# A change to a kernel

A Trainium2 kernel in Tile. Each change is traced through the code before it is run; then its result is given, and at the end why.

## The inputs

From the reference program:

~~~python
D_MODEL = 1024
BATCH = 1
SEQ = 256
DEPTH = 2
N_A = DEPTH // 2
N_B = DEPTH - N_A
CONV_W = 3
N_HEADS = 16
HEAD_DIM = D_MODEL // N_HEADS
ATT_DIM = N_HEADS * HEAD_DIM
MOBA_BLOCK = 256
MOBA_TOP_K = 3
Q_CHUNK = 128
N_BUCKETS = 32
MAX_EXACT = N_BUCKETS // 2
REL_MAX_DIST = 128
D_FF = 2816
FFN_CONV_W = 3
EPS = 1e-6
NEG = -1e30
kernel_name = "yoco_shortconv_moba_convglu"
_drawn_inputs = setup_inputs
def setup_inputs(seed: int = 0) -> dict:
    key = jax.random.key(seed)
    ks = jax.random.split(key, 20)
    f32 = jnp.float32
    nrm = lambda k, shape, sc: (jax.random.normal(k, shape, f32) * sc)
    gain = lambda k, shape: 1.0 + 0.05 * jax.random.normal(k, shape, f32)
    return {
        "x": jax.random.normal(ks[0], (BATCH, SEQ, D_MODEL), f32),
        "a_norm": gain(ks[1], (N_A, D_MODEL)),
        "a_w_in": nrm(ks[2], (N_A, D_MODEL, 3 * D_MODEL), D_MODEL ** -0.5),
        "a_conv": nrm(ks[3], (N_A, CONV_W, D_MODEL), CONV_W ** -0.5),
        "a_w_out": nrm(ks[4], (N_A, D_MODEL, D_MODEL), D_MODEL ** -0.5),
        "kv_norm": gain(ks[5], (D_MODEL,)),
        "w_k": nrm(ks[6], (D_MODEL, ATT_DIM), D_MODEL ** -0.5),
        "w_v": nrm(ks[7], (D_MODEL, ATT_DIM), D_MODEL ** -0.5),
        "b_norm": gain(ks[8], (N_B, D_MODEL)),
        "b_w_q": nrm(ks[9], (N_B, D_MODEL, ATT_DIM), D_MODEL ** -0.5),
        "b_w_o": nrm(ks[10], (N_B, ATT_DIM, D_MODEL), ATT_DIM ** -0.5),
        "rel_bias": nrm(ks[11], (N_BUCKETS, N_HEADS), 0.5),
        "f_norm": gain(ks[12], (DEPTH, D_MODEL)),
        "f_w_up": nrm(ks[13], (DEPTH, D_MODEL, 2 * D_FF), D_MODEL ** -0.5),
        "f_conv": nrm(ks[14], (DEPTH, FFN_CONV_W, 2 * D_FF), FFN_CONV_W ** -0.5),
        "f_conv_b": nrm(ks[15], (DEPTH, 2 * D_FF), 0.02),
        "f_w_down": nrm(ks[16], (DEPTH, D_FF, D_MODEL), D_FF ** -0.5),
        "final_norm": gain(ks[17], (D_MODEL,)),
    }
def setup_inputs(seed=0):
    import zlib
    import numpy as np
    out = dict(_drawn_inputs(seed))
    spreads = {}
    factors = {'kv_norm': 5.23, 'b_norm': 8.0, 'f_conv_b': 3.465}
    for name, (base, spread) in spreads.items():
        noise = np.random.default_rng([zlib.crc32(name.encode()), seed]).standard_normal(out[name].shape)
        drawn = base * np.exp(spread * noise) if base else spread * noise
        out[name] = __import__('jax').numpy.asarray(drawn.astype(out[name].dtype))
    for name, factor in factors.items():
        out[name] = (out[name] * factor).astype(out[name].dtype)
    return out
~~~

## The kernel

This version passes the check below.

~~~python
import math
from contextlib import ExitStack
import numpy as np
import concourse.bass as bass
import concourse.tile as tile
from concourse import mybir
from concourse._compat import with_exitstack
from concourse.masks import make_identity
F32 = mybir.dt.float32
F32R = mybir.dt.float32r
I32 = mybir.dt.int32
AF = mybir.ActivationFunctionType
OP = mybir.AluOpType
S = 256
D = 1024
KT = D // 128
NH = 16
FF = 2816
FJ = FF // 128
EPS = 1e-6
NEG = -1e30
N_BUCKETS = 32
MAX_EXACT = 16
REL_MAX_DIST = 128
BIG = 2 * KT * 128
SMALL = KT * 128
P_AN, P_KVN, P_BN, P_FN, P_FIN, P_CONV, P_FCW, P_FCB = 0, 8, 16, 24, 40, 48, 72, 336
P_ALL = 424
OUT_SHAPE = (S, D)
def f32(ap):
    return ap.bitcast(F32)
@with_exitstack
def yoco_kernel(ctx: ExitStack, tc: tile.TileContext, t: dict, out: bass.AP):
    nc = tc.nc
    V, A, G, PE = nc.vector, nc.scalar, nc.gpsimd, nc.tensor
    const = ctx.enter_context(tc.tile_pool(name="const", bufs=1))
    wpool = ctx.enter_context(tc.tile_pool(name="wpool", bufs=1))
    act = ctx.enter_context(tc.tile_pool(name="act", bufs=2))
    tmp = ctx.enter_context(tc.tile_pool(name="tmp", bufs=2))
    dram = ctx.enter_context(tc.tile_pool(name="dram", bufs=1, space=bass.MemoryType.DRAM))
    psum = ctx.enter_context(tc.tile_pool(name="psum", bufs=1, space=bass.MemoryType.PSUM))
    ctx.enter_context(tc.manual_schedule())
    HALVES = (slice(0, 256), slice(256, 512))
    RAW_BUFS = {"B": 3, "S": 3}
    by_tag = {"B": [], "S": []}
    ptr = {"B": [0, 0], "S": [0, 0]}
    class Unit:
        def __init__(self, src, n, slots=(0, 1, 2)):
            self.src, self.n, self.tag = src, n, "B" if n == BIG else "S"
            self.raw = self.hi = self.lo = None
            self.used = False
            mine = by_tag[self.tag]
            self.at = len(mine)
            last = {s: max([u.at for u in mine if u.slot == s], default=-1) for s in slots}
            self.slot = min(slots, key=lambda s: (last[s], s))
            self.prev = mine[last[self.slot]] if last[self.slot] >= 0 else None
            mine.append(self)
        def load(self, part=0, parts=1):
            if self.raw is None:
                self.raw = wpool.tile([128, self.n], F32, name="raw" + self.tag, bufs=RAW_BUFS[self.tag])
            c = slice(part * self.n // parts, (part + 1) * self.n // parts)
            nc.sync.dma_start(self.raw[:, c], self.src[:, c])
        def split_hi(self, part=0, parts=1):
            if self.hi is None:
                self.hi = wpool.tile([128, self.n], F32R, name=f"hi{self.tag}{self.slot}")
            c = slice(part * self.n // parts, (part + 1) * self.n // parts)
            A.activation(self.hi[:, c], self.raw[:, c], AF.Copy)
        def split_lo(self, part=0, parts=1):
            if self.lo is None:
                self.lo = wpool.tile([128, self.n], F32R, name=f"lo{self.tag}{self.slot}")
            c = slice(part * self.n // parts, (part + 1) * self.n // parts)
            V.tensor_sub(self.lo[:, c], self.raw[:, c], f32(self.hi[:, c]))
        def v(self, part, m):
            return part.rearrange("p (a m c) -> p a m c", m=m, c=self.n // (m * KT))
    def hi(tag, part=0, parts=1):
        n = ptr[tag][0]
        if n < len(by_tag[tag]) and (by_tag[tag][n].prev is None or by_tag[tag][n].prev.used):
            by_tag[tag][n].split_hi(part, parts)
            ptr[tag][0] += part == parts - 1
    def lo(tag, part=0, parts=1):
        n = ptr[tag][1]
        if n < len(by_tag[tag]) and by_tag[tag][n].hi is not None:
            by_tag[tag][n].split_lo(part, parts)
            if part == parts - 1:
                ptr[tag][1] += 1
                if n + RAW_BUFS[tag] < len(by_tag[tag]):
                    by_tag[tag][n + RAW_BUFS[tag]].load()
    MC = [Unit(t["w_mc"][j], BIG) for j in range(KT)]
    MB, MO = [], []
    for j in range(KT):
        MB.append(Unit(t["w_mb"][j], SMALL))
        if j >= 3:
            MO += [Unit(t["w_mo"][i], SMALL) for i in ((0, 1) if j == 3 else (j - 2,))]
    MO += [Unit(t["w_mo"][j], SMALL) for j in (KT - 2, KT - 1)]
    UP, DN = [None, None], [None, None]
    UP[0] = [Unit(t["w_up"][0, i], BIG) for i in range(FJ)]
    DN[0] = [Unit(t["w_dn"][0, i], SMALL) for i in range(FJ)]
    heads = [("v", 0), ("v", 1), ("v", 2)] + [("q", j) for j in range(KT)] + [("v", 3)]
    WH = {k: Unit(t["w_v" if k[0] == "v" else "w_qk"][k[1]], BIG, (0, 1)) for k in heads}
    WO = [Unit(t["w_o"][j], SMALL) for j in range(KT)]
    UP[1] = [Unit(t["w_up"][1, i], BIG, (0, 1) if i < 2 else (0, 1, 2)) for i in range(FJ)]
    DN[1] = [Unit(t["w_dn"][1, i], SMALL) for i in range(FJ)]
    ones = const.tile([128, 128], F32, name="ones")
    G.memset(ones, 1.0)
    each = const.tile([128, 192], F32R, name="each")[:, 48:176]
    warm = psum.tile([128, 512], F32, name="misc", bufs=1)
    for _ in range(10):
        PE.matmul(warm[:, :128], ones, ones, start=True, stop=True)
    first = const.tile([128, 1], F32, name="first")
    A.activation(first, ones[:, 0:1], AF.Copy)
    A.activation(each, ones, AF.Copy, scale=1.0 / D)
    xT = act.tile([128, KT, S], F32, name="xres", bufs=1)
    pk = const.tile([128, P_ALL], F32, name="pk")
    nc.scalar.dma_start(pk[:, :P_FCW], t["pk"][:, :P_FCW])
    for q in range(4):
        nc.sync.dma_start(xT[:, 2 * q:2 * q + 2, :], t["xT"][:, 2 * q:2 * q + 2, :])
        MC[0].load(q, 4)
        MB[0].load(q, 4)
    for q in range(4):
        MC[1].load(q, 4)
    MB[1].load()
    MC[2].load()
    for u in by_tag["S"][2:RAW_BUFS["S"]]:
        u.load()
    nc.sync.dma_start(pk[:, P_FCW:], t["pk"][:, P_FCW:])
    rb = tmp.tile([33, NH + 16], F32, name="rb", bufs=1)[:, :NH]
    ident = const.tile([128, 128], F32, name="ident")
    make_identity(nc, ident)
    def par(c, k=0):
        return pk[:, c + k:c + k + 1]
    def mm3(o, wh, wl, xh, xl, start, stop):
        PE.matmul(o, wh, xh, start=start, stop=False, skip_group_check=True)
        PE.matmul(o, wh, xl, start=False, stop=False, skip_group_check=True)
        PE.matmul(o, wl, xh, start=False, stop=stop, skip_group_check=True)
    def up_step(u, o, xh, xl, m, ks=range(KT), first=0, again=False):
        assert u.lo is not None
        wh, wl = u.v(u.hi, m), u.v(u.lo, m)
        for k in ks:
            h, lw = (xh.again, xl.again) if again and k == 0 else (xh[:, k, :], xl[:, k, :])
            for i in range(m):
                mm3(o[:, i, :], wh[:, k, i, :], wl[:, k, i, :], h, lw,
                    start=(k == first and i == 0), stop=(k == KT - 1))
        u.used = ks[-1] == KT - 1
    def down_bank(u, b, acc, hh, hl, first, last):
        for m in (2 * b, 2 * b + 1):
            mm3(acc[b][:, m % 2, :], u.hi[:, m * 128:(m + 1) * 128], u.lo[:, m * 128:(m + 1) * 128],
                hh, hl, start=(first and m % 2 == 0), stop=last)
    def token_bank(u, b, acc, hh, hl, first, last, c=slice(0, 512)):
        tok, f = slice(b // 2 * 128, b // 2 * 128 + 128), slice(b % 2 * 512 + c.start, b % 2 * 512 + c.stop)
        o = acc[b].rearrange("p a s -> p (a s)")[:, c]
        PE.matmul(o, hh[:, tok], u.hi[:, f], start=first, stop=False, skip_group_check=True)
        PE.matmul(o, hh[:, tok], u.lo[:, f], start=False, stop=False, skip_group_check=True)
        PE.matmul(o, hl[:, tok], u.hi[:, f], start=False, stop=last, skip_group_check=True)
    def down_step(u, acc, h, first=False, bank=down_bank):
        assert u.lo is not None
        for b in range(4):
            bank(u, b, acc, *h, first, False)
        u.used = True
    def down_last(u2, acc, h2, bank=down_bank):
        for b in range(4):
            for n in range(2):
                assert u2[n].lo is not None
                bank(u2[n], b, acc, *h2[n], False, n == 1)
        for u in u2:
            u.used = True
    def token_last(us, acc, hs):
        for u in us:
            assert u.lo is not None
        for n, u in enumerate(us):
            for b in (0, 1):
                token_bank(u, b, acc, *hs[n], False, n == len(us) - 1)
        for b in (2, 3):
            for n, u in enumerate(us):
                final = n == len(us) - 1
                if b == 3 and final:
                    for c in HALVES:
                        token_bank(u, b, acc, *hs[n], False, True, c)
                else:
                    token_bank(u, b, acc, *hs[n], False, final)
        for u in us:
            u.used = True
    def acc_bank():
        return psum.tile([128, 2, S], F32, name="acc", bufs=4)
    def up_bank():
        return psum.tile([128, 2, S], F32, name="up", bufs=3)
    def rev(a):
        return a[..., ::-1]
    def same(a):
        return a
    def shifted(pool, name, tag, rows, **kw):
        t = pool.tile([128, rows * S + 64], F32R, name=name, tag=tag, **kw)
        return t[:, 48:48 + rows * S].rearrange("p (k s) -> p k s", s=S)
    class Rows:
        def __init__(self, name, moved):
            t = act.tile([128, (KT + 1) * S + 64], F32R, name=name, tag=name)
            self.again = t[:, 32:32 + S]
            self.rows = t[:, 48 + S:48 + S + KT * S].rearrange("p (k s) -> p k s", s=S)
            self.moved = moved
        def __getitem__(self, i):
            return self.again[:, i[2]] if self.moved and i[1] == 0 else self.rows[i]
    def parts_tiles(moved=False):
        return Rows("xh", moved), Rows("xl", moved)
    def tile_0_again(xh, xl):
        A.activation(xh.again, f32(xh[:, 0, :]), AF.Copy)
        V.tensor_copy(xl.again, f32(xl[:, 0, :]))
    def split_act(src, n):
        h, lw = (tmp.tile([128, 384 + 64], F32R, name="s" + x, tag="z" + x, bufs=4)[:, 16:16 + n]
                 for x in "hl")
        return (h, lw), lambda: A.activation(h, src, AF.Copy), lambda: V.tensor_sub(lw, src, f32(h))
    def scaled_hi(x, gain, ks, xh, order=same):
        for k in ks:
            A.activation(xh[:, k, :], order(x[:, k, :]), AF.Identity, scale=par(gain, k))
    def scaled_lo(x, gain, ks, xh, xl, order=same):
        for k in ks:
            V.scalar_tensor_tensor(xl[:, k, :], order(x[:, k, :]), par(gain, k), f32(xh[:, k, :]),
                                   op0=OP.mult, op1=OP.subtract)
    def squares(x, sq, q):
        A.activation(sq[:, 2 * q:2 * q + 2, :], x[:, 2 * q:2 * q + 2, :], AF.Square)
    def sum_squares(sq, half, order=same):
        f = 4 * half
        V.tensor_add(sq[:, f:f + 2, :], sq[:, f:f + 2, :], sq[:, f + 2:f + 4, :])
        if half:
            V.tensor_add(sq[:, 0:2, :], sq[:, 0:2, :], sq[:, 4:6, :])
            V.tensor_add(sq[:, 2, :], order(sq[:, 0, :]), order(sq[:, 1, :]))
            parts, high, low = split_act(sq[:, 2, :], S)
            high()
            low()
            return parts
    def square_tile():
        return act.tile([128, KT, S], F32, name="sq", tag="oh", bufs=1)
    def boundary(acc, x, gain, order=same, moved=False):
        xh, xl = parts_tiles(moved)
        sq = square_tile()
        for q in range(5):
            if q < 4:
                V.tensor_add(x[:, 2 * q:2 * q + 2, :], acc[q], x[:, 2 * q:2 * q + 2, :])
                scaled_hi(x, gain, (2 * q, 2 * q + 1), xh, order)
            if q:
                scaled_lo(x, gain, (2 * q - 2, 2 * q - 1), xh, xl, order)
                squares(x, sq, q - 1)
        sum_squares(sq, 0)
        lo("B", 0, 2)
        parts = sum_squares(sq, 1, order)
        lo("B", 1, 2)
        return xh, xl, parts
    def rstd_rows(parts, n=0):
        ps = psum.tile([128, 512], F32, name="misc", bufs=1)
        PE.matmul(ps[:, :S], each, parts[0], start=True, stop=False, skip_group_check=True)
        PE.matmul(ps[:, :S], each, parts[1], start=False, stop=True, skip_group_check=True)
        r = act.tile([128, 2, S], F32, name="rr", bufs=1)
        w = tmp.tile([128, 2, S], F32, name="u", bufs=2)
        ms, a, y = w[:, 0, :], w[:, 1, :], r[:, n, :]
        V.tensor_scalar(ms, ps[:, :S], EPS, None, op0=OP.add)
        V.tensor_scalar(y.bitcast(I32), ms.bitcast(I32), -0.5, float(0x5F1FFFF9), op0=OP.mult, op1=OP.add)
        V.tensor_mul(a, y, y)
        V.scalar_tensor_tensor(a, a, -0.703952253, ms, op0=OP.mult, op1=OP.mult)
        V.scalar_tensor_tensor(y, a, 0.703952253 * 2.38924456, y, op0=OP.add, op1=OP.mult)
        V.tensor_mul(a, y, y)
        V.tensor_mul(a, a, ms)
        V.tensor_scalar(ms, a, 0.375, -1.25, op0=OP.mult, op1=OP.add)
        V.tensor_mul(a, ms, a)
        V.scalar_tensor_tensor(y, a, 1.875, y, op0=OP.add, op1=OP.mult)
        return r
    def column(y, c, out):
        V.tensor_tensor_reduce(tmp.tile([128, 128], F32, name="dg", tag="bias"), ident, y[:, c * 128:c * 128 + 128],
                               1.0, 0.0, OP.mult, OP.add, out)
    ext_d = dram.tile([NH, 384], F32, name="ext_d")
    def bias_load():
        nc.sync.dma_start(rb, t["rb"])
        hot = tmp.tile([33, 384], F32, name="hot", tag="sc", bufs=4)
        nc.sync.dma_start(hot, t["hot"])
        return hot
    def bias_table(hot):
        ps = up_bank().rearrange("p a s -> p (a s)")
        PE.matmul(ps[:NH, :384], rb, hot, start=True, stop=True)
        e = tmp.tile([NH, 384], F32, name="ext", tag="pr", bufs=4)
        A.activation(e, ps[:NH, :384], AF.Copy)
        nc.scalar.dma_start(ext_d, e)
    def bias_pair(j):
        b = tmp.tile([128, 2, S], F32, name="bias", tag="bias")
        nc.sync.dma_start(b, bass.AP(tensor=ext_d.tensor, offset=ext_d.offset + 2 * j * 384,
                                     ap=[[1, 128], [384, 2], [1, S]]))
        return b
    def tap(o, u, w, back):
        V.scalar_tensor_tensor(o[:, back:], u[:, :S - back], w, o[:, back:], op0=OP.mult, op1=OP.add)
    mc, mb, z = {}, {}, {}
    xh, xl = parts_tiles()
    mc[0], mb[0] = up_bank(), acc_bank()
    for q in range(4):
        scaled_hi(xT, P_AN, (2 * q, 2 * q + 1), xh)
        scaled_lo(xT, P_AN, (2 * q, 2 * q + 1), xh, xl)
        hi("B", q, 4)
        lo("B", q, 4)
        hi("S", q, 4)
        lo("S", q, 4)
        up_step(MC[0], mc[0], xh, xl, 2, (2 * q, 2 * q + 1))
        up_step(MB[0], mb[0], xh, xl, 1, (2 * q, 2 * q + 1))
    sq = square_tile()
    for q in range(4):
        hi("B", q, 4)
        squares(xT, sq, q)
        lo("B", q, 4)
        if q == 2:
            sum_squares(sq, 0)
    sq = sum_squares(sq, 1)
    tile_0_again(xh, xl)
    hi("S")
    lo("S")
    rr = None
    def mixer_a(j, fill=None):
        w = [par(P_CONV, 3 * j + n) for n in range(3)]
        m = tmp.tile([128, 2, S], F32, name="u", bufs=2)
        V.tensor_mul(m[:, 1, :], mc[j][:, 0, :], rr[:, 1, :])
        V.tensor_mul(m[:, 0, :], mc[j][:, 1, :], m[:, 1, :])
        o = tmp.tile([128, 2, S], F32, name="cv", bufs=2)
        A.activation(o[:, 0, :], m[:, 0, :], AF.Identity, scale=w[2])
        hi("B")
        if fill:
            lo(fill)
        tap(o[:, 0, :], m[:, 0, :], w[1], 1)
        tap(o[:, 0, :], m[:, 0, :], w[0], 2)
        V.tensor_mul(o[:, 1, :], o[:, 0, :], rr[:, 0, :])
        return o[:, 1, :]
    def mixer_b(j, o, fill=None):
        hid = tmp.tile([128, S], F32, name="hid", tag="pr", bufs=4)
        V.tensor_mul(hid, mb[j][:, 0, :], o)
        z[j], zh, zl = split_act(hid, S)
        zh()
        if fill:
            lo(fill)
        zl()
    mc[1] = acc_bank()
    up_step(MC[1], mc[1], xh, xl, 2, range(1, 7), first=1)
    rr = rstd_rows(sq)
    for q in range(4):
        hi("B", q, 4)
        lo("B", q, 4)
    hi("S")
    hi("B")
    up_step(MC[1], mc[1], xh, xl, 2, (0, 7), first=1, again=True)
    mb[1] = acc_bank()
    up_step(MB[1], mb[1], xh, xl, 1)
    mc[2] = up_bank()
    up_step(MC[2], mc[2], xh, xl, 2)
    A.activation(rr[:, 1, :], rr[:, 0, :], AF.Square)
    lo("S")
    mb[2] = psum.tile([128, 512], F32, name="misc", bufs=1).rearrange("p (a s) -> p a s", s=S)
    up_step(MB[2], mb[2], xh, xl, 1)
    for i in range(2):
        o = mixer_a(i, "B")
        hi("S")
        mixer_b(i, o, "S")
    hi("S")
    mc[3] = up_bank()
    up_step(MC[3], mc[3], xh, xl, 2)
    mixer_b(2, mixer_a(2, "S"))
    mb[3] = up_bank()
    up_step(MB[3], mb[3], xh, xl, 1)
    o = mixer_a(3, "B")
    hi("S")
    mixer_b(3, o, "S")
    acc = [acc_bank() for _ in range(4)]
    for i in range(2):
        down_step(MO[i], acc, z[i], first=(i == 0))
        hi("S")
        lo("S")
    for j in range(4, KT):
        mc[j] = up_bank()
        up_step(MC[j], mc[j], xh, xl, 2)
        o = mixer_a(j, "S")
        mb[j] = up_bank()
        up_step(MB[j], mb[j], xh, xl, 1)
        hi("S")
        mixer_b(j, o, "B" if j < KT - 1 else "S")
        if j < KT - 1:
            lo("S")
        if j == KT - 3:
            lo("B")
        down_step(MO[j - 2], acc, z[j - 2])
        hi("S")
        if j == KT - 1:
            lo("S")
    down_last(MO[KT - 2:], acc, [z[KT - 2], z[KT - 1]])
    xh, xl, sq = boundary(acc, xT, P_FN)
    hi("S")
    LAG = 3
    def ffn(layer, xh, xl, sq, bank=down_bank, between=None):
        ub, hd, low = {}, {}, {}
        up, dn = UP[layer], DN[layer]
        def conv(j, last=False):
            c0 = 2 * FJ * layer + j
            cw = [[par(P_FCW, 3 * (c0 + half * FJ) + n) for n in range(3)] for half in range(2)]
            u = tmp.tile([128, 2, S], F32, name="u", bufs=2)
            V.tensor_mul(u, ub[j], rr[:, 0:1, :].to_broadcast([128, 2, S]))
            if j:
                low[j - 1]()
            if not last:
                lo("B")
            o = tmp.tile([128, 2, S], F32, name="cv", bufs=2)
            for half in range(2):
                A.activation(o[:, half, :], u[:, half, :], AF.Identity, scale=cw[half][2],
                             bias=par(P_FCB, c0 + half * FJ))
            hi("B")
            for back in (1, 2):
                for half in range(2):
                    tap(o[:, half, :], u[:, half, :], cw[half][2 - back], back)
            return o
        def gate(j, o, last=False):
            sl = tmp.tile([128, S], F32, name="sl", tag="sc", bufs=4)
            hi("S")
            A.activation(sl, o[:, 0, :], AF.Silu)
            lo("S", 0, 1 + last)
            hid = tmp.tile([128, S], F32, name="hid", tag="pr", bufs=4)
            V.tensor_mul(hid, sl, o[:, 1, :])
            hd[j], zh, low[j] = split_act(hid, S)
            zh()
            if last:
                lo("S", 1, 2)
                low[j]()
        acc = None
        for i in range(FJ):
            ub[i] = up_bank()
            if i == 1:
                up_step(up[1], ub[1], xh, xl, 2, range(0, 4))
                rr = rstd_rows(sq)
                lo("S")
                A.activation(first, ones[:, 0:1], AF.Silu)
                up_step(up[1], ub[1], xh, xl, 2, range(4, 8))
                gate(0, conv(0))
            else:
                up_step(up[i], ub[i], xh, xl, 2)
            last = i == FJ - 1
            if i:
                o = conv(i, last)
                if not last:
                    gate(i, o)
            if i == 0 and between:
                between()
            if i >= LAG:
                if i == LAG:
                    acc = [acc_bank() for _ in range(4)]
                down_step(dn[i - LAG], acc, hd[i - LAG], first=(i == LAG), bank=bank)
            if last:
                gate(i, o, True)
            elif i == FJ - 2:
                hi("S")
                lo("S")
            if i == 0:
                hi("B")
        if bank is token_bank:
            token_last(dn[FJ - 3:], acc, [hd[j] for j in range(FJ - 3, FJ)])
        else:
            down_step(dn[FJ - 3], acc, hd[FJ - 3])
            down_last(dn[FJ - 2:], acc, [hd[FJ - 2], hd[FJ - 1]])
        return acc
    acc = ffn(0, xh, xl, sq)
    hot = bias_load()
    xvh, xvl, sq = boundary(acc, xT, P_KVN, rev)
    xqh, xql = parts_tiles()
    vs = wpool.tile([128, 2, D], F32, name="vs", tag="hiB2")
    oh = None
    ol = shifted(act, "ol", "ol", KT, bufs=1)
    vb, qb, qs, sb, pr, pt, ps_, ob, bias = {}, {}, {}, {}, {}, {}, {}, {}, {}
    rr, ycol = None, tmp.tile([128, 8], F32, name="nw")
    def v_step(n, ks=range(KT)):
        u = WH["v", n]
        assert u.lo is not None
        wh, wl = u.v(u.hi, 1), u.v(u.lo, 1)
        for k in ks:
            for c in range(2):
                tok = slice(c * 128, (c + 1) * 128)
                o = vb[n][:, c, :]
                PE.matmul(o, xvh[:, k, tok], wh[:, k, 0, :], start=(k == 0 and c == 0), stop=False,
                          skip_group_check=True)
                PE.matmul(o, xvh[:, k, tok], wl[:, k, 0, :], start=False, stop=False, skip_group_check=True)
                PE.matmul(o, xvl[:, k, tok], wh[:, k, 0, :], start=False, stop=(k == KT - 1),
                          skip_group_check=True)
        u.used = ks[-1] == KT - 1
    def v_out(n):
        cols = slice(n * 256, (n + 1) * 256)
        A.activation(vs[:, 0, cols], vb[n][:, 0, :], AF.Identity, scale=ycol[:, 0:1])
        V.tensor_scalar(vs[:, 1, cols], vb[n][:, 1, :], ycol[:, 1:2], None, op0=OP.mult)
    def qk_step(j, ks=range(KT)):
        u = WH["q", j]
        assert u.lo is not None
        wh, wl = u.v(u.hi, 2), u.v(u.lo, 2)
        for k in ks:
            mm3(qb[j][:, 0, :], wh[:, k, 0, :], wl[:, k, 0, :], xqh[:, k, :], xql[:, k, :],
                start=(k == 0), stop=(k == KT - 1))
            mm3(qb[j][:, 1, :], wh[:, k, 1, :], wl[:, k, 1, :], xvh[:, k, :], xvl[:, k, :],
                start=False, stop=(k == KT - 1))
        u.used = ks[-1] == KT - 1
    def qk_out(j):
        qs[j] = tmp.tile([128, 2, S], F32, name="u", bufs=2)
        V.tensor_mul(qs[j], qb[j], rr)
    PAIRS = ((0, 1), (2, 3))
    CHUNKS = ((0, slice(0, 256), slice(0, 256)), (1, slice(256, 384), slice(0, 128)))
    def flat(bank):
        return bank.rearrange("p a s -> p (a s)")
    def score_place(h, n):
        p, e = h // 2, h % 2
        return (e, slice(p * 256, p * 256 + 256)) if n == 0 else (2 + e, slice(p * 128, p * 128 + 128))
    def place(h, n):
        return (h // 2, slice(h % 2 * 256, h % 2 * 256 + 256)) if n == 0 else (2, slice(h * 128, h * 128 + 128))
    def scores(g):
        a, b, c = (flat(acc_bank()) for _ in range(3))
        sb[g] = [a, b, psum.tile([128, 512], F32, name="misc", bufs=1), c]
        for n, tok, ks in ((0, slice(128, 256), slice(0, 256)), (1, slice(0, 128), slice(128, 256))):
            for p in range(2):
                q = qs[2 * g + p]
                for e in range(2):
                    i, cols = score_place(2 * p + e, n)
                    d = slice(e * 64, (e + 1) * 64)
                    PE.matmul(sb[g][i][:, cols], q[d, 0, tok], q[d, 1, ks], start=(p == 0), stop=True,
                              skip_group_check=True)
    def softmax(g, p):
        st = tmp.tile([128, 16], F32, name="st", bufs=4)
        sc, mine = {}, {}
        for h in PAIRS[p]:
            sc[h] = tmp.tile([128, 384], F32, name="sc", tag="sc", bufs=4)
            pr[g, h] = tmp.tile([128, 384], F32, name="pr", tag="pr", bufs=4)
            for n, cols, bc in CHUNKS:
                b, at = score_place(h, n)
                mine[h, n] = h % 2 * 2 + n
                V.tensor_tensor_reduce(sc[h][:, cols], sb[g][b][:, at], bias[2 * g + p][:, h % 2, bc], 1.0, 3.0e38,
                                       OP.add, OP.min, st[:, mine[h, n]:mine[h, n] + 1])
        def exps():
            for h in PAIRS[p]:
                for n, cols, _ in CHUNKS:
                    i = mine[h, n]
                    A.activation(pr[g, h][:, cols], sc[h][:, cols], AF.Exp, scale=-1.0, bias=st[:, i:i + 1],
                                 accum_out=st[:, 4 + i:5 + i])
        def finish():
            V.reciprocal(st[:, 8:12], st[:, 4:8])
            for h in PAIRS[p]:
                for n, cols, _ in CHUNKS:
                    i = mine[h, n]
                    V.tensor_scalar(pr[g, h][:, cols], pr[g, h][:, cols], st[:, 8 + i:9 + i], None, op0=OP.mult)
        return exps, finish
    def transposes(g, banks):
        pt[g] = banks
        for p in range(2):
            for h in PAIRS[p]:
                b, at = place(h, 0)
                PE.transpose(banks[b][:, at.start:at.start + 128], pr[g, h][:, 256:384], ident)
                PE.transpose(banks[b][:, at.start + 128:at.stop], pr[g, h][:, 128:256], ident)
        for h in range(4):
            PE.transpose(banks[2][:, place(h, 1)[1]], pr[g, h][:, 0:128], ident)
    def pt_out(g):
        ps_[g] = [tmp.tile([128, 512], F32, name="pT", tag=tag, bufs=4) for tag in ("zh", "zh", "zl")]
        A.activation(ps_[g][0], pt[g][0], AF.Copy)
        V.tensor_copy(ps_[g][1], pt[g][1])
        A.activation(ps_[g][2], pt[g][2], AF.Copy)
    def pv(g, bank):
        o = ob[g] = bank()
        for p in range(2):
            for c, q in ((1, slice(0, 256)), (0, slice(128, 256))):
                for e in range(2):
                    f = (2 * g + p) * 128 + e * 64
                    b, cols = place(2 * p + e, 1 - c)
                    PE.matmul(o[e * 64:e * 64 + 64, p, q], vs[:, c, f:f + 64], ps_[g][b][:, cols],
                              start=(p == 0 and c == 1), stop=(c == 0), skip_group_check=True)
    def o_out(g):
        j = slice(2 * g, 2 * g + 2)
        A.activation(oh[:, j, :], ob[g], AF.Copy)
        V.tensor_sub(ol[:, j, :], ob[g], f32(oh[:, j, :]))
    class Held:
        used = False
    next(u for u in UP[1] if u.slot == 2).prev = Held
    fin = {}
    exps = {}
    def group(g):
        if g:
            transposes(g - 1, [flat(acc_bank()) for _ in range(3)])
        qk_out(2 * g + 1)
        if g:
            pt_out(g - 1)
        scores(g)
        if g:
            pv(g - 1, up_bank)
        hi("B")
        for p in range(2):
            exps[p], fin[p] = softmax(g, p)
        exps[0]()
        if g:
            A.activation(oh[:, 2 * g - 2:2 * g, :], ob[g - 1], AF.Copy)
        exps[1]()
        lo("B")
        if g:
            V.tensor_sub(ol[:, 2 * g - 2:2 * g, :], ob[g - 1], f32(oh[:, 2 * g - 2:2 * g, :]))
        fin[0]()
    for kind, n in heads:
        if kind == "v":
            vb[n] = acc_bank() if n < 3 else up_bank()
            if n == 1:
                v_step(1, range(0, 4))
                bias_table(hot)
                rr = rstd_rows(sq, 1)
                for c in range(2):
                    column(rr[:, 1, :], c, ycol[:, c:c + 1])
                v_step(1, range(4, 8))
                oh = shifted(act, "oh", "oh", KT, bufs=1)
            elif n == 2:
                v_step(2)
                A.activation(rr[:, 0, :], rev(rr[:, 1, :]), AF.Copy, scale=-0.125)
                for j in range(2):
                    bias[j] = bias_pair(j)
            else:
                v_step(n)
            if n == 0:
                scaled_hi(xT, P_BN, range(0, 6), xqh)
                hi("B")
                scaled_hi(xT, P_BN, range(6, 8), xqh)
                lo("B")
            elif n == 1:
                scaled_lo(xT, P_BN, range(0, 4), xqh, xql)
                hi("B")
                lo("B")
                scaled_lo(xT, P_BN, range(4, 8), xqh, xql)
                v_out(0)
            elif n == 2:
                hi("B")
                lo("B")
                v_out(1)
                v_out(2)
                A.activation(first, ones[:, 0:1], AF.Exp)
            else:
                v_out(3)
        else:
            qb[n] = up_bank()
            qk_step(n)
            if n % 2:
                group(n // 2)
                for j in (n + 1, n + 2):
                    if j < KT:
                        bias[j] = bias_pair(j)
            else:
                qk_out(n)
                if n:
                    fin[1]()
                hi("B")
                lo("B")
                if n:
                    hi("S")
                    lo("S")
    fin[1]()
    def wo(j):
        down_step(WO[j], acc, (oh[:, j, :], ol[:, j, :]), first=(j == 0))
        if j < 5:
            hi("S")
            lo("S")
    acc = [acc_bank() for _ in range(4)]
    wo(0)
    wo(1)
    transposes(3, [flat(up_bank()), flat(up_bank()), psum.tile([128, 512], F32, name="misc", bufs=1)])
    pt_out(3)
    hi("B")
    lo("B")
    wo(2)
    pv(3, up_bank)
    o_out(3)
    Held.used = True
    for j in range(3, KT - 2):
        wo(j)
        if j == 3:
            hi("B")
    down_last(WO[KT - 2:], acc, [(oh[:, j, :], ol[:, j, :]) for j in (KT - 2, KT - 1)])
    xh, xl, sq = boundary(acc, xT, P_FN + KT, moved=True)
    hi("S")
    xt = act.tile([128, 4, 512], F32, name="xt", tag="ol", bufs=1)
    gb = act.tile([128, D], F32, name="gb", tag="xl")
    y = act.tile([128, 4, 512], F32, name="y", tag="xh")
    nc.sync.dma_start(gb, t["gf"].to_broadcast([128, D]))
    def turn():
        for b in range(4):
            ps = acc_bank().rearrange("p a s -> p (a s)")
            for m in range(4):
                k = b % 2 * 4 + m
                PE.transpose(ps[:, m * 128:(m + 1) * 128], xT[:, k, b // 2 * 128:b // 2 * 128 + 128], ident)
            A.activation(xt[:, b, :], ps, AF.Copy)
    acc = ffn(1, xh, xl, sq, token_bank, turn)
    w = tmp.tile([128, 16], F32, name="nl", bufs=1)
    def gain(b):
        return gb[:, b % 2 * 512:b % 2 * 512 + 512]
    def total(b, n, c=slice(0, 512)):
        V.tensor_add(xt[:, b, c], acc[b].rearrange("p a s -> p (a s)")[:, c], xt[:, b, c])
        A.activation(tmp.tile([128, 512], F32, name="junk", tag="u")[:, c], xt[:, b, c], AF.Square,
                     scale=D ** -0.5, accum_out=w[:, n:n + 1])
    def gained(b, c=slice(0, 512)):
        V.tensor_mul(y[:, b, c], xt[:, b, c], gain(b)[:, c])
    def rstd(n, last, r):
        G.tensor_add(w[:, r:r + 1], w[:, last:last + 1], w[:, n:n + 1])
        G.tensor_tensor(w[:, r:r + 1], w[:, r:r + 1], w[:, 7:8], op=OP.pow)
    def give(b, eng, c=slice(0, 512)):
        f = b % 2 * 512
        eng.dma_start(out[b // 2 * 128:b // 2 * 128 + 128, f + c.start:f + c.stop], y[:, b, c])
    G.memset(w[:, 7:8], -0.5)
    total(0, 0)
    G.tensor_scalar(w[:, 0:1], w[:, 0:1], EPS, None, op0=OP.add)
    total(1, 1)
    rstd(0, 1, 2)
    gained(0)
    gained(1)
    total(2, 3)
    G.tensor_scalar(w[:, 3:4], w[:, 3:4], EPS, None, op0=OP.add)
    gained(2)
    for b in (0, 1):
        A.activation(y[:, b, :], y[:, b, :], AF.Identity, scale=w[:, 2:3])
        give(b, nc.sync)
    for n, c in enumerate(HALVES):
        total(3, 4 + n, c)
    G.tensor_scalar(w[:, 3:4], w[:, 4:5], w[:, 3:4], None, op0=OP.add)
    rstd(3, 5, 6)
    gained(3)
    r = w[:, 6:7]
    A.activation(y[:, 2, HALVES[0]], y[:, 2, HALVES[0]], AF.Identity, scale=r)
    V.tensor_scalar(y[:, 3, :], y[:, 3, :], r, None, op0=OP.mult)
    give(3, nc.sync)
    V.tensor_scalar(y[:, 2, HALVES[1]], y[:, 2, HALVES[1]], r, None, op0=OP.mult)
    give(2, nc.scalar)
def _buckets():
    n = np.arange(S)
    large = MAX_EXACT + (np.log(np.maximum(n, 1).astype(np.float32) / np.float32(MAX_EXACT))
                         / np.float32(math.log(REL_MAX_DIST / MAX_EXACT))
                         * np.float32(N_BUCKETS - MAX_EXACT)).astype(np.int32)
    return np.where(n < MAX_EXACT, n, np.minimum(large, N_BUCKETS - 1))
def _hot():
    b = _buckets()
    h = np.zeros((33, 384), np.float32)
    for i in range(384):
        d = min(i - 127, S - 1)
        h[b[d] if d >= 0 else 32, i] = -1.0
    return h
def _lay_out(i):
    a = {k: np.asarray(v) for k, v in i.items()}
    c = np.ascontiguousarray
    kpc = lambda w: w.reshape(KT, 128, -1)
    cols = lambda v: v.reshape(-1, 128).T
    r = {}
    r["xT"] = c(a["x"][0].T.reshape(KT, 128, S).transpose(1, 0, 2))
    win = kpc(a["a_w_in"][0]).reshape(KT, 128, 3, KT, 128)
    r["w_mc"] = c(win[:, :, 1:3].transpose(3, 1, 0, 2, 4)).reshape(KT, 128, BIG)
    r["w_mb"] = c(win[:, :, 0].transpose(2, 1, 0, 3)).reshape(KT, 128, SMALL)
    r["w_mo"] = c(a["a_w_out"][0].reshape(KT, 128, D))
    up = a["f_w_up"].reshape(2, KT, 128, 2, FJ, 128)
    r["w_up"] = c(up.transpose(0, 4, 2, 1, 3, 5)).reshape(2, FJ, 128, BIG)
    r["w_dn"] = c(a["f_w_down"].reshape(2, FJ, 128, D))
    r["w_v"] = c(kpc(a["w_v"]).reshape(KT, 128, 4, 256).transpose(2, 1, 0, 3)).reshape(4, 128, BIG)
    qk = np.stack([kpc(a["b_w_q"][0]).reshape(KT, 128, KT, 128), kpc(a["w_k"]).reshape(KT, 128, KT, 128)], 3)
    r["w_qk"] = c(qk.transpose(2, 1, 0, 3, 4)).reshape(KT, 128, BIG)
    r["w_o"] = c(a["b_w_o"][0].reshape(KT, 128, D))
    r["pk"] = c(np.concatenate([
        cols(a["a_norm"][0]), cols(a["kv_norm"]), cols(a["b_norm"][0]),
        cols(a["f_norm"].reshape(-1)), cols(a["final_norm"]),
        a["a_conv"][0].reshape(3, KT, 128).transpose(2, 1, 0).reshape(128, -1),
        a["f_conv"].reshape(2, 3, 2 * FJ, 128).transpose(3, 0, 2, 1).reshape(128, -1),
        a["f_conv_b"].reshape(4 * FJ, 128).T], 1))
    r["gf"] = c(a["final_norm"].reshape(1, D))
    r["rb"] = c(np.concatenate([a["rel_bias"], np.full((1, NH), NEG, np.float32)], 0))
    r["hot"] = _hot()
    return r
def kernel(**inputs):
    import concourse.bacc as _bacc
    from concourse.bass_utils import run_bass_kernel_spmd as _run
    arrays = _lay_out(inputs)
    nc = _bacc.Bacc("TRN2", target_bir_lowering=False, num_devices=1, dynamic_dma_scratch_size=2048)
    t = {n: nc.dram_tensor(n, v.shape, mybir.dt.from_np(v.dtype), kind="ExternalInput").ap()
         for n, v in arrays.items()}
    out = nc.dram_tensor("out", OUT_SHAPE, F32, kind="ExternalOutput").ap()
    with tile.TileContext(nc) as tc:
        yoco_kernel(tc, t, out)
    r = _run(nc, [arrays], core_ids=[0])
    return np.asarray(r.results[0]["out"]).reshape(1, S, D)
~~~

## The check

Each version is built for the chip and then run in the instruction-level simulator with its race detector on. The run must end, and the outputs must be finite and agree with the reference within bounds. A version can fail by a data race, a semaphore race, a deadlock, NaN or inf, wrong values, a read of memory that it has not written, or a refusal by the build. The simulator fills memory that was never written with NaN and refuses most reads of bytes that still belong to an earlier tile. Tile gives a tile its slot at its first write; tiles of one tag take their slots in the order in which the code first writes them, while other ready work may be reordered; a deadlock over slots is found when the kernel is built. The race detector takes semaphore waits and drains, with what follows from them, as order. Queue order serves between TensorE's matmuls and transposes, except in the row-tile case below; on another engine it does not order a compute instruction's write after an earlier compute instruction's read, whatever the distance. It also counts as data races, when nothing orders them, two engines on one PSUM bank and 32-partition quadrant, reads included; two matmuls from different row tiles of one tiling mode into one bank and quadrant; and two Pool instructions in which different Q7 cores both read or both write the same 16 partitions, the cores being counted from each operand's start partition. A wait on an engine's compute instruction covers its earlier compute instructions. Most reads of SBUF or PSUM bytes last written under another tensor's name are refused, padding included.

## Change 1, to the kernel above

~~~diff
--- before.py
+++ after.py
@@ -330,14 +330,16 @@
             lo(fill)
         zl()
     mc[1] = acc_bank()
-    up_step(MC[1], mc[1], xh, xl, 2, range(1, 7), first=1)
-    rr = rstd_rows(sq)
+    up_step(MC[1], mc[1], xh, xl, 2, range(1, 8), first=1)
     for q in range(4):
+        if q == 2:
+            rr = rstd_rows(sq)
         hi("B", q, 4)
         lo("B", q, 4)
     hi("S")
     hi("B")
-    up_step(MC[1], mc[1], xh, xl, 2, (0, 7), first=1, again=True)
+    up_step(MC[1], mc[1], xh, xl, 2, (0,), first=1, again=True)
+    MC[1].used = True
     mb[1] = acc_bank()
     up_step(MB[1], mb[1], xh, xl, 1)
     mc[2] = up_bank()
@@ -596,8 +598,6 @@
                 v_step(1, range(0, 4))
                 bias_table(hot)
                 rr = rstd_rows(sq, 1)
-                for c in range(2):
-                    column(rr[:, 1, :], c, ycol[:, c:c + 1])
                 v_step(1, range(4, 8))
                 oh = shifted(act, "oh", "oh", KT, bufs=1)
             elif n == 2:
@@ -617,12 +617,13 @@
                 hi("B")
                 lo("B")
                 scaled_lo(xT, P_BN, range(4, 8), xqh, xql)
-                v_out(0)
             elif n == 2:
                 hi("B")
                 lo("B")
-                v_out(1)
-                v_out(2)
+                for c in range(2):
+                    column(rr[:, 1, :], c, ycol[:, c:c + 1])
+                for i in range(3):
+                    v_out(i)
                 A.activation(first, ones[:, 0:1], AF.Exp)
             else:
                 v_out(3)
~~~

### Trace

1. The hunks in order.
- Hunk 1a: the first `up_step(MC[1], ...)` covers k = 1..7 instead of 1..6. It touches bank `mc[1]` (tag `acc`) and the flag `MC[1].used`.
- Hunk 1b: `rstd_rows(sq)` moves into the split loop at q == 2. It touches PSUM `misc`, tag `rr` (bufs 1) and tag `u` (bufs 2).
- Hunk 1c: the second `up_step(MC[1])` covers only k = 0, then `MC[1].used = True` is set by hand.
- Hunk 2: the two `column(...)` calls leave n == 1. They touch tag `bias` (tile `dg`) and `ycol`.
- Hunk 3: `v_out(0)` leaves n == 1. At n == 2 the columns and `v_out(0..2)` follow the two `bias_pair` calls. This touches `vs` (tag `hiB2`), `vb[0..2]` (tag `acc`) and tag `bias`.

2. The flag `used` in hunk 1a. `up_step` ends with `u.used = ks[-1] == KT - 1`. With `range(1, 7)`, 6 == 7 is False. With `range(1, 8)`, 7 == 7 is True, so `MC[1].used` is now True while its k = 0 matmuls are not yet written. Does any `hi` act on that?

3. Slots of the B units. `slot = min(slots, key=(last[s], s))` gives MC[0] slot 0, MC[1] slot 1, MC[2] slot 2, MC[3] slot 0 with prev MC[0], and MC[4] slot 1 with prev MC[1]. The pointer `ptr["B"][0]` runs as follows.
- The first loop splits MC[0], pointer 1.
- The squares loop splits MC[1], pointer 2.
- The changed loop splits MC[2], pointer 3.
- The single `hi("B")` before the second `up_step` takes MC[3]. Its prev MC[0] is used (last ks (6, 7)), so it splits and the pointer becomes 4.

No further `hi("B")` stands between that call and the k = 0 step, so MC[4] is not split into `hiB1` early. The question of step 2 closes on the call count.

4. The flag after hunk 1c. The step with ks = (0,) sets `used` to 0 == 7, False, and `MC[1].used = True` restores it. The next `hi("B")` is in `mixer_a(0, "B")`, and it takes MC[4] as before, after all reads of MC[1] are written.

5. Accumulation in `mc[1]`. `start=(k == first and i == 0)` with first = 1 fires once, at k = 1, i = 0. Columns 256..511 (i = 1) find their bits cleared and overwrite, which is the first idiom given in the Trainium skill, PSUM — Partial Sum Buffer. k = 0 has start False and adds, reading `xh.again`, `xl.again` written by `tile_0_again` earlier. All eight k appear once.

The difference is that `stop=True` now falls at k = 7, before the k = 0 matmuls, and the final matmul carries stop False. The same page states that `last_mm` has no observable effect and the bits stay set. Each call in `mm3` passes `skip_group_check=True`. The `misc` matmuls of `rstd_rows` clear another bank. The sum is unchanged.

6. `rstd_rows` at q == 2. Its input `sq` is the pair from `sum_squares(sq, 1)`, written before. `r` and `w` are first written in this call, and `misc` was last held by `warm`. The first use of `rr` is `A.activation(rr[:, 1, :], rr[:, 0, :], AF.Square)`, later in program order. Its VectorE neighbours are now `lo("B", 1, 4)` and `lo("B", 2, 4)`, which touch `loB2` and raw tiles only. Its two matmuls wait on nothing that is written later. No cycle arises here.

7. `ycol` and `rr` in hunks 2 and 3. `column` reads `rr[:, 1, :]`, written by `rstd_rows(sq, 1)` at n == 1. `v_out(i)` reads `ycol[:, 0:1]` and `ycol[:, 1:2]` after both columns in program order. The data edges hold.

8. Tag `acc`, 4 slots. `vb[0]`, `vb[1]`, `vb[2]` take three slots and are now all held until n == 2. `bias_table` uses `up_bank()` and `rstd_rows` uses `misc`. The next `acc_bank()` calls are in `scores(0)`. Three of four slots suffice while v runs.

9. Tag `bias`. The pool is `tmp` with `bufs=2`, and neither `name="dg", tag="bias"` nor `name="bias", tag="bias"` overrides it, so there are two slots of 2048 bytes per partition. The first writes in the passing order are:
- dg0 and dg1 at n == 1, each written by one instruction and never read, so each is released at once;
- `bias[0]` and `bias[1]` at n == 2, which take the two freed slots;
- `bias[2]` and `bias[3]` after `group(0)`, once the softmax has read the first pair.

The first writes in the new order are `bias[0]` and `bias[1]` in the `elif n == 2` block with `v_step(2)`, then dg0 and dg1 in the second `elif n == 2` block. Tiles of one tag are first written in code order, so `bias[0]` and `bias[1]` occupy both slots and dg0 needs one of them released.

10. What releases them? `bias[0]` is last read by the `tensor_tensor_reduce` calls of `softmax(0, 0)` (`bias[2 * g + p]`), and `bias[1]` by those of `softmax(0, 1)`. Both read `sb[0]`, so the chain runs backwards through `scores(0)`, which calls `acc_bank()` three times (a, b, c) while `vb[0..2]` hold three of the four slots.
- Bank a can take the free slot. Bank b needs `vb[0]` released and bank c another `vb`.
- Heads 0 and 1 with n = 0 read `score_place` indices 0 and 1, so `softmax(0, 0)` reads b. Heads 2 and 3 give the same indices, so `softmax(0, 1)` reads b too.
- Releasing any `vb[i]` needs `v_out(i)`, whose ScalarE read uses `scale=ycol[:, 0:1]`.
- `ycol[:, 0:1]` is the output of the first `column`, the instruction that writes dg0.

The cycle is: `column` 0 waits for a `bias` slot, that slot waits for `softmax(0, ·)`, the softmax waits for the scores in bank b, bank b waits for `v_out`, and `v_out` waits for `column` 0. It is made of data and slot dependencies only, so reordering ready work cannot break it. Under `tc.manual_schedule()`, if the VectorE queue keeps program order, `column` also stands ahead of the softmax reduces on that queue, which shortens the cycle.

11. Remaining places. The three `v_out` calls have ScalarE and VectorE reading columns of the same bank `vb[n]` across all quadrants. Tile serialises same-bank pairs of two engines within one tile, so that is ordered. `vs` is first written later than before; its slot `hiB2` is freed by the last slot-2 unit of UP[0], and the head units use slots (0, 1) only. No tile grows, so no space sum is needed.

12. Weighing. Hunk 1 closes in steps 3 to 6, its weakest point being the early `stop`, which at most could draw a complaint that `skip_group_check=True` appears to switch off. The slot cycle of steps 9 and 10 holds on every schedule and is met when the kernel is built, before any simulation. The forecast is a deadlock over the two `bias` slots, found at build.

Verdict before the run: it deadlocks (chance of passing: 4 in 100).

### Result

The version deadlocked.

~~~text
DeadlockException: Deadlock detected!
Tile dg_3808 (needed by I-3809, InstCustomDveAnt from kernel.py::265) is waiting for a slot of tag 'bias' of pool 'tmp' (bufs=2); all of that tag's slots are held by bias_3798, bias_3800.
Tile rawB_3874 (needed by I-3875, InstDMACopy from kernel.py::62) is waiting for a slot of tag 'rawB' (without tag= or offset=, a tile's tag is its name) of pool 'wpool' (bufs=3); all of that tag's slots are held by rawB_3662, rawB_3742, rawB_3806.
If the tiles on a line above must be live at the same time, raise bufs= for their tag or give some of them another tag.
  line 771, in kernel: with tile.TileContext(nc) as tc:
~~~

## Trying a fix

Steps 9 and 10 found this fault: `dg_3808` is the first `column` tile, and `bias_3798` and `bias_3800` are the pairs holding both slots of tag `bias` (bufs=2). The `rawB_3874` line is likely only work stalled behind it. The columns must precede the pairs.

~~~diff
--- before.py
+++ after.py
@@ -604,6 +604,4 @@
                 v_step(2)
                 A.activation(rr[:, 0, :], rev(rr[:, 1, :]), AF.Copy, scale=-0.125)
-                for j in range(2):
-                    bias[j] = bias_pair(j)
             else:
                 v_step(n)
@@ -623,4 +621,6 @@
                 for c in range(2):
                     column(rr[:, 1, :], c, ycol[:, c:c + 1])
+                for j in range(2):
+                    bias[j] = bias_pair(j)
                 for i in range(3):
                     v_out(i)
~~~

The first writes of tag `bias` are again dg0, dg1, `bias[0]`, `bias[1]`; each dg is released after its own instruction, so two slots suffice and no space is added. The pair loads now follow the raw load of `lo("B")` on the sync queue, but for its slot that load waits only for earlier splits. The deferred `v_out` calls still precede `scores(0)`. A hidden fault could lie in the early `stop` of `mc[1]`, though `pv` also reads columns without a stop. Chance of passing: 88 in 100.

The patched version passed the check.

The run confirms that columns first, then pairs, ends the deadlock, and that hunk 1 passes with it; neither was tested alone, nor run on a chip. The patch cures the fault and keeps the deferred columns and all three `v_out` calls. It gives up the place of the first two bias loads ahead of the splits at `n == 2`; as in the kernel above, they wait for the columns to release the slots. That order is not the only possible remedy: the message also names more `bufs` or another tag. It is also not `pv` that reads the columns without a stop: `pv` writes columns 0..127 of each pair's half of `ob` without a stop, and `group` and `o_out` read them.

## Why change 1 failed

The deciding rule is Tile's, as the check states it: a slot is taken at the first write, and tiles of one tag are first written in code order. The message supplies the holders. Before the change, both `column` calls stood at n == 1, ahead of the `bias_pair` calls, so each unread `dg` tile gave up its slot before a long-lived pair tile needed it.

On a chip. The build stops while the instructions are being ordered, so no program exists and nothing reaches a chip.

The trace in hindsight. Steps 9 and 10 decided it: the order of first writes on tag `bias`, and the cycle behind it. The message names the same tag and holders.

Step 6 is false in one phrase, "touch `loB2` and raw tiles only": `split_lo` also reads `self.hi`, here `hiB2`. The verdict does not depend on it.

The remark in step 10 on VectorE queue order under `tc.manual_schedule()` was conditional; the `rawB` line likely fits it.

The trace named no second fault, and none showed. The early `stop` doubted in step 12 remains in the patched version, so the builder and simulator accept it.

To carry over. When a change alters the order in which tiles of a shared tag are first written, list for each such tile the earlier ones that may still hold a slot, and count them against `bufs`. If they fill the slots, follow their last uses back to see whether these depend, by data, slots or queue order, on the instruction that waits for a slot.
